# A change to a kernel

A Trainium2 kernel in raw Bass for eight cores. Each change is traced through the code before it is run; then its result is given, and at the end why.

## The inputs

From the reference program:

~~~python
D_MODEL = 1024
BATCH = 8
SEQ = 2048
DEPTH = 1
D_MIX = D_MODEL
D_REC = D_MIX // 2
D_ATT = D_MIX - D_REC
N_LRU_BLOCKS = 8
LRU_BLOCK = D_REC // N_LRU_BLOCKS
LRU_C = 8.0
CONV_WIDTH = 4
HEAD_DIM = 64
N_HEADS = D_ATT // HEAD_DIM
DILATED_PATTERNS = ((128, 1), (512, 4), (2048, 16))
ROPE_THETA = 10000.0
NORM_EPS = 1e-6
NEG_INF = -1e30
D_IN_PROJ = 2 * D_REC + 4 * D_ATT
SPLIT_IDX = (D_REC, 2 * D_REC, 2 * D_REC + D_ATT, 2 * D_REC + 2 * D_ATT, 2 * D_REC + 3 * D_ATT)
def setup_inputs(seed: int = 0) -> dict:
    key = jax.random.key(seed)
    ks = jax.random.split(key, 20)
    D = D_MODEL
    nrm = lambda k, shape, fan_in: jax.random.normal(k, shape, jnp.float32) * fan_in ** -0.5
    x = jax.random.normal(ks[0], (BATCH, SEQ, D), jnp.float32)
    c = jax.random.normal(ks[1], (BATCH, D), jnp.float32)
    offsets = jax.random.randint(ks[2], (BATCH, 1), 0, 4096, dtype=jnp.int32)
    positions = offsets + jnp.arange(SEQ, dtype=jnp.int32)[None, :]
    w_ada = nrm(ks[3], (DEPTH, D, 3 * D), D) * 0.5
    b_ada = 0.02 * jax.random.normal(ks[4], (DEPTH, 3 * D), jnp.float32)
    norm_pre = 1.0 + 0.1 * jax.random.normal(ks[5], (DEPTH, D), jnp.float32)
    norm_post = 1.0 + 0.1 * jax.random.normal(ks[6], (DEPTH, D), jnp.float32)
    w_in = nrm(ks[7], (DEPTH, D, D_IN_PROJ), D)
    conv_w = nrm(ks[8], (DEPTH, CONV_WIDTH, D_REC), CONV_WIDTH)
    conv_b = 0.02 * jax.random.normal(ks[9], (DEPTH, D_REC), jnp.float32)
    w_rg_a = nrm(ks[10], (DEPTH, N_LRU_BLOCKS, LRU_BLOCK, LRU_BLOCK), LRU_BLOCK)
    b_rg_a = 0.02 * jax.random.normal(ks[11], (DEPTH, D_REC), jnp.float32)
    w_rg_x = nrm(ks[12], (DEPTH, N_LRU_BLOCKS, LRU_BLOCK, LRU_BLOCK), LRU_BLOCK)
    b_rg_x = 0.02 * jax.random.normal(ks[13], (DEPTH, D_REC), jnp.float32)
    a_c = jax.random.uniform(ks[14], (DEPTH, D_REC), jnp.float32, 0.9, 0.999)
    a_base = a_c ** (1.0 / LRU_C)
    lru_lambda = jnp.log(a_base) - jnp.log1p(-a_base)
    norm_rec = 1.0 + 0.1 * jax.random.normal(ks[15], (DEPTH, D_REC), jnp.float32)
    norm_att = 1.0 + 0.1 * jax.random.normal(ks[16], (DEPTH, D_ATT), jnp.float32)
    w_out = nrm(ks[17], (DEPTH, D_MIX, D), D_MIX)
    return {'x': x, 'c': c, 'positions': positions, 'w_ada': w_ada, 'b_ada': b_ada,
            'norm_pre': norm_pre, 'norm_post': norm_post, 'w_in': w_in, 'conv_w': conv_w,
            'conv_b': conv_b, 'w_rg_a': w_rg_a, 'b_rg_a': b_rg_a, 'w_rg_x': w_rg_x,
            'b_rg_x': b_rg_x, 'lru_lambda': lru_lambda, 'norm_rec': norm_rec,
            'norm_att': norm_att, 'w_out': w_out}
~~~

## The kernel

This version passes the check below. Parts that the changes do not touch are left out, as marked.

~~~python
import contextlib
import numpy as np
import concourse.bass as bass
import concourse.mybir as mybir
from concourse.ap import AP
from concourse.bass_utils import run_bass_kernel_spmd
F32 = mybir.dt.float32
BF16 = mybir.dt.bfloat16
I32 = mybir.dt.int32
ALU = mybir.AluOpType
AF = mybir.ActivationFunctionType
D = 1024
S = 2048
NB = 16
EPS = 1e-6
PI = float(np.pi)
def view(ap, dims, off=0):
    return AP(ap.tensor, ap.offset + off, [list(ap.ap[0])] + [list(d) for d in dims])
class Sems:
    def __init__(self, nc, st):
        self.nc, self.st, self.made = nc, st, {}
    def __call__(self, name):
        if name not in self.made:
            self.made[name] = self.st.enter_context(self.nc.semaphore(name))
        return self.made[name]
PP_C, PP_NPRE, PP_CONVW, PP_CONVB, PP_BA, PP_BX, PP_LAM, PP_NREC, PP_NATT, PP_INVF, PP_BSH, PP_BSC = 0, 8, 16, 32, 36, 40, 44, 48, 52, 56, 88, 96
NPP = 104
SM_SC, SM_G1, SM_SHIFT, SM_C4, SM_N4, SM_N8, SM_SS, SM_STD, SM_RSTD = 0, 8, 16, 24, 28, 32, 36, 52, 68
SM_CARRY, SM_ONE, SM_SSP, SM_STDP, SM_RSTDP, SM_POSF, SM_SP, SM_HB, SM_LNH = 84, 88, 96, 112, 128, 144, 160, 164, 172
FILL = [[("q", 2 * s), ("v", 2 * s), ("q", 2 * s + 1), ("v", 2 * s + 1)] for s in range(8)]
# ... lines 31 to 34 left out
NS = 16
QK = [f for slot in FILL for f in slot if f[0] in "qk"]
QKI = {f: i for i, f in enumerate(QK)}
XN_SLOT = {0: 1, 2: 2, 4: 3}
XT_SLOT = {1: 1, 3: 2, 5: 3}
GN_SLOT = 11
PROJ = [(s, p) for s in range(NS) for p in range(2 + len(FILL[s]))]
PROJI = {sp: n for n, sp in enumerate(PROJ)}
def build_program():
    nc = bass.Bass("TRN2", target_bir_lowering=False)
    x_d = nc.dram_tensor("x", [S, D], F32, kind="ExternalInput").ap()
    pp_d = nc.dram_tensor("pp", [128, NPP], F32, kind="ExternalInput").ap()
    pos_d = nc.dram_tensor("pos", [128, NB], I32, kind="ExternalInput").ap()
    wada_d = nc.dram_tensor("w_ada", [D, 3 * D], F32, kind="ExternalInput").ap()
    rows_d = nc.dram_tensor("rows", [1, 4 * D], F32, kind="ExternalInput").ap()
    wlru_d = nc.dram_tensor("w_lru", [8 * 128, D], F32, kind="ExternalInput").ap()
    watt_d = nc.dram_tensor("w_att", [4 * 128, 4 * D], F32, kind="ExternalInput").ap()
    wout_d = nc.dram_tensor("w_out", [D, D], F32, kind="ExternalInput").ap()
    wbd_d = nc.dram_tensor("wbd", [128, 8 * 128], F32, kind="ExternalInput").ap()
    mask_d = nc.dram_tensor("maskT", [128, 256], F32, kind="ExternalInput").ap()
    vscr_d = nc.dram_tensor("vscr", [S, 512], BF16, kind="Internal").ap()
    out_d = nc.dram_tensor("out", [S, D], F32, kind="ExternalOutput").ap()
    NW = 53000
    with contextlib.ExitStack() as st:
        big = st.enter_context(nc.sbuf_tensor("big", [128, NW], F32))
        ps = st.enter_context(nc.psum_tensor("ps", [128, 4096], F32))
        sem = Sems(nc, st)
        def bank(b, lo=0, hi=512, p0=0, p1=128):
            return ps[p0:p1, b * 512 + lo:b * 512 + hi]
        def bank16(b, p0=0, p1=128):
            return ps[p0:p1, b * 512:(b + 1) * 512].bitcast(BF16)
        cur = [0]
        def alloc(nwords):
            o = cur[0]
            cur[0] += nwords
            assert cur[0] <= NW, cur[0]
            return o
        def f32v(off, n, p0=0, p1=128):
            return big[p0:p1, off:off + n]
        def b16v(off, n, p0=0, p1=128):
            return big[p0:p1, off:off + n // 2].bitcast(BF16)
# ... lines 76 to 87 left out
        maskT = b16v(o_mask, 256)
# ... lines 89 to 91 left out
        ones32 = f32v(o_ones32, 128)
# ... lines 93 to 95 left out
        def smc(c0, n=1):
            return sm[:, c0:c0 + n]
        def ppc(c0, n=1):
            return pp[:, c0:c0 + n]
        o_hT = alloc(8 * S // 2)
# ... lines 101 to 109 left out
        WX = [b16v(o_WX + g * 2048, 8 * 512).rearrange("p (c k n) -> p c k n", c=4, k=8) for g in range(2)]
        WA = [b16v(o_WA + g * 2048, 8 * 512).rearrange("p (k n) -> p k n", k=8) for g in range(2)]
        W_OF = {"v": WA[0], "q": WA[1], "k": WA[0], "g": WA[1]}
        cosF = f32v(o_cs, NB * 32)
        sinS = f32v(o_cs + NB * 32, NB * 64)
        XA = [f32v(o_LT + cj * 516, 516) for cj in range(4)]
# ... lines 116 to 118 left out
        SGA = [b16v(o_t + 1024 + i * 256, 512) for i in range(3)]
        SQ = [b16v(o_t + 1792 + i * 256, 512) for i in range(4)]
        RBC = f32v(o_t + 2816, 512)
        QR = [b16v(o_t + 3328 + i * 256, 512) for i in range(2)]
        A2 = [f32v(o_t + 3840 + i * 512, 512) for i in range(2)]
        o_R = o_yT + 4096
        XC, II, RR, AA = [[f32v(o_R + (2 * g + i) * 512, 512) for i in range(2)] for g in range(4)]
        QT = b16v(o_QT, 4 * S).rearrange("p (j t) -> p j t", j=4)
        KT = b16v(o_KT, 4 * S).rearrange("p (j t) -> p j t", j=4)
# ... lines 128 to 130 left out
        wada_sl = [f32v(o, 2048) for o in o_wada]
        acc = f32v(o_R, 2048)
# ... lines 133 to 139 left out
        mask32 = f32v(o_mask32, 256)
        posi = big[:, o_ang + 2048:o_ang + 2048 + NB].bitcast(I32)
        ANG = f32v(o_ang, 512)
        KI = big[:, o_ang + 512:o_ang + 1024].bitcast(I32)
        KF = f32v(o_ang + 1024, 512)
        SN = f32v(o_ang + 1536, 512)
# ... lines 146 to 160 left out
        LD = [f32v(o_LD + s * 512, 512) for s in range(2)]
        TN = f32v(o_TN, 512)
        YB4 = [f32v(o_YB + s * 512, 512) for s in range(4)]
        SQ4 = [b16v(o_SQ + s * 256, 512) for s in range(4)]
        RB = f32v(o_RB, 512)
        TRI_LE = maskT[:, 0:128]
        TRI_GE = maskT[:, 128:256]
# ... lines 168 to 172 left out
        def before(s):
            return [QKI[f] for f in FILL[s - 1][2:] if f[0] in "qk"] if s >= 1 else []
        def here(s):
            return [QKI[f] for f in FILL[s][:2] if f[0] in "qk"] if s < NS else []
        def pbank(s, p):
            return bank(2 + PROJI[s, p] % 4)
        def gate_bank(s, g):
            return g if s < NS - 1 else 6 + g
        def projection_read(n):
            s, p = PROJ[n]
            if p < 2:
                return ("a_xa", s + 1) if p == 0 else ("a_ga", s + 1)
            kind, i = FILL[s][p - 2]
            if kind == "v":
                return "a_v", i + 1
            if kind == "g":
                return "a_gb", i + 1
            return "v_rot", 2 * QKI[kind, i] + 2
        TR = [("x", 0, 0), ("x", 0, 1)]
# ... lines 192 to 198 left out
        TRI = {u: i for i, u in enumerate(TR)}
        TRI["x", 0, 2], TRI["x", 0, 3] = -6, -5
        def tr_bank(u):
            return 6 + TRI[u] % 2 if TRI[u] >= 0 else 6 + TRI[u]
        def transpose_read(u):
            if u[0] == "x":
                return [("v_hT" if u[2] % 2 else "a_hT", 4 * u[1] + 2 * (u[2] // 2) + 2)]
            if u[0] == "gn":
                return [("v_gnb", u[1] + 1)]
            return [("a_qk", u[1] + 1)]
        items = [(c, j, k) for c in range(4) for j in range(4) for k in range(5) if not (c == 0 and k == 3)]
        NI = len(items)
# ... lines 211 to 245 left out
            else:
                for r in range(16):
                    mm.append((bank(bN, r, 512, r0, r1)[:, ::16], V3[:, r, h, :], Pt[pt][:, a, 32 * r:32 * r + 32], "N"))
                    mm.append((bank(bD, r, 512, r0, r1)[:, ::16], ones64, Pt[pt][:, a, 32 * r:32 * r + 32], "D"))
            return mm
        block = st.enter_context(nc.Block())
        @block.sync
        def _(sp):
            sp.dma_start(out=pp, in_=pp_d).then_inc(sem("ld_pp"), 16)
            def ld_ada(kc):
                sp.dma_start(out=wada_sl[kc], in_=wada_d[kc * 128:(kc + 1) * 128, 0:2 * D]).then_inc(sem("ld_wada%d" % kc), 16)
            def ld_x(blk):
                if blk >= 4:
                    sp.wait_ge(sem("v_xn"), blk - 3)
                sp.dma_start(out=xs[blk % 4], in_=x_d[blk * 128:(blk + 1) * 128, :]).then_inc(sem("ld_x%d" % (blk % 4)), 16)
            ld_ada(0)
            sp.dma_start(out=posi, in_=pos_d).then_inc(sem("ld_pos"), 16)
            ld_x(0)
            sp.dma_start(out=mask32, in_=mask_d).then_inc(sem("ld_mask"), 16)
            for t in range(1, 4):
                ld_ada(t)
                ld_x(t)
            for t in range(4, 8):
                ld_ada(t)
            sp.dma_start(out=wbd.rearrange("p g m -> p (g m)"), in_=wbd_d).then_inc(sem("ld_wbd"), 16)
            for t in range(4, NB):
                ld_x(t)
            sp.wait_ge(sem("v_xn"), NB)
            for kc in range(8):
                if kc >= 2:
                    sp.wait_ge(sem("v_accg"), kc - 1)
                sp.dma_start(out=wg_sl[kc % 2], in_=wada_d[kc * 128:(kc + 1) * 128, 2 * D:3 * D]).then_inc(sem("ld_wg%d" % (kc % 2)), 16)
            for i in range(2):
                sp.wait_ge(sem("v_accg"), 7 + i)
                sp.dma_start(out=wg_sl[i], in_=AP(rows_d.tensor, (2 + i) * D, [[0, 128], [1, D]])).then_inc(sem("ld_wg%d" % i), 16)
            sp.wait_ge(sem("a_v"), NB)
            sp.dma_start(out=vscr_d.rearrange("(b p) e -> p b e", p=128), in_=V1.rearrange("p b h m -> p b (h m)")).then_inc(sem("st_vscr"), 16)
            sp.wait_ge(sem("st_vscr"), 16)
            sp.wait_ge(sem("t_ga"), NS)
            sp.dma_start(out=V2.rearrange("p (n r) h m -> p n (r h m)", n=4),
                         in_=vscr_d.rearrange("(n i r) e -> i n (r e)", n=4, r=4)).then_inc(sem("ld_v2"), 16)
            sp.wait_ge(sem("t_gb"), 16)
            sp.dma_start(out=V3.rearrange("p b h m -> p b (h m)").rearrange("p b e -> p (b e)"),
                         in_=vscr_d.rearrange("(i r) e -> i (r e)", r=16)).then_inc(sem("ld_v3"), 16)
            sp.wait_ge(sem("t_s"), NI)
            for t in range(NB + 2):
                if t < NB:
                    if t >= 4:
                        sp.wait_ge(sem("p_add"), t - 3)
                    sp.dma_start(out=xs5[t % 4], in_=x_d[t * 128:(t + 1) * 128, :]).then_inc(sem("ld_xr%d" % (t % 4)), 16)
                blk = t - 2
                if blk >= 0:
                    sp.wait_ge(sem("p_add"), blk + 1)
                    sp.dma_start(out=out_d[blk * 128:(blk + 1) * 128, :], in_=T5[blk % 4]).then_inc(sem("st_out%d" % (blk % 4)), 16)
            for s in range(4):
                sp.wait_ge(sem("st_out%d" % s), 16 * (NB // 4))
        @block.gpsimd
        def _(pool):
            def load_x(g, cj):
                r0 = (g * 4 + cj) * 128
                pool.dma_start(out=WX[g][:, cj].rearrange("p k n -> p (k n)"), in_=wlru_d[r0:r0 + 128, :]).then_inc(sem("ld_p%s%d" % ("xg"[g], cj)), 16)
            def load_w(kind):
                r0 = "vqkg".index(kind) * 128
                pool.dma_start(out=W_OF[kind].rearrange("p k n -> p (k n)"), in_=watt_d[r0:r0 + 128, :]).then_inc(sem("ld_w" + kind), 16)
            c = sem("p_const")
            pool.memset(sm, 0.0).then_inc(c, 1)
            pool.wait_ge(c, 1)
            pool.memset(smc(SM_LNH), float(np.log(0.5))).then_inc(c, 1)
            pool.memset(ones32, 1.0).then_inc(c, 1)
            pool.memset(ident32, 0.0).then_inc(c, 1)
            pool.wait_ge(c, 4)
            pool.affine_select(out=ident32, in_=ident32, pattern=[[-1, 128]], compare_op=ALU.not_equal, fill=1.0,
                               base=0, channel_multiplier=1).then_inc(c, 1)
            pool.memset(onesb, 1.0).then_inc(c, 1)
            pool.memset(ones64, 1.0).then_inc(c, 1)
            pool.wait_ge(sem("ld_wada4"), 16)
            load_x(0, 0)
            load_x(1, 0)
            pool.wait_ge(sem("ld_wada6"), 16)
            load_w("v")
            load_w("q")
            for cj in range(1, 4):
                load_x(0, cj)
                load_x(1, cj)
            pool.wait_ge(sem("v_acc"), 8)
            for cj in range(4):
                pool.memset(XA[cj][:, 0:4], 0.0).then_inc(sem("p_xa0"), 1)
            def tail(s):
                X = XA[s % 4]
                pool.wait_ge(sem("v_conv"), 4 * s + 4)
                pool.tensor_copy(out=X[:, 1:4], in_=X[:, 513:516]).then_inc(sem("p_tail"), 1)
            for s in range(NS):
                if s == 7:
                    pool.wait_ge(sem("t_v"), NB)
# ... lines 340 to 358 left out
            for blk in range(NB):
                s = blk % 4
                pool.wait_ge(sem("v_t5"), blk + 1)
                pool.wait_ge(sem("ld_xr%d" % s), 16 * (blk // 4 + 1))
                pool.tensor_tensor(out=T5[s], in0=T5[s], in1=xs5[s], op=ALU.add).then_inc(sem("p_add"), 1)
        @block.tensor
        def _(pe):
            def turn(n):
                if n >= 4:
                    name, v = projection_read(n - 4)
                    pe.wait_ge(sem(name), v)
                return bank(2 + n % 4)
            def tr_turn(u):
                if TRI[u] >= 2:
                    for name, v in transpose_read(TR[TRI[u] - 2]):
                        pe.wait_ge(sem(name), v)
                return tr_bank(u)
            def x_transpose(tc, p):
                pe.wait_ge(sem("v_xn"), 4 * tc + 4)
                pb = bank16(tr_turn(("x", tc, p)))
                for b in range(4):
                    for kk in range(2):
                        ins = pe.transpose(out=pb[:, kk * 512 + b * 128:kk * 512 + (b + 1) * 128],
                                           in_=xn[b][:, (2 * p + kk) * 128:(2 * p + kk + 1) * 128], identity=ident)
                ins.then_inc(sem("t_xT"), 1)
            def ada_columns():
                pe.wait_ge(sem("v_acc"), 8)
                pe.wait_ge(sem("p_const"), 3)
                for i in range(16):
                    ins = pe.matmul(bank(5, i, i + 1), lhsT=acc[:, i * 128:(i + 1) * 128], rhs=ones32[:, 0:1], start=True, stop=True)
                ins.then_inc(sem("t_modc"), 1)
            def modulated(tc):
                pe.wait_ge(sem("a_hT"), 4 * tc + 4)
                pe.wait_ge(sem("v_hT"), 4 * tc + 4)
            def in_proj(g, s):
                tc, cj = s // 4, s % 4
                if s < 4:
                    pe.wait_ge(sem("ld_p%s%d" % ("xg"[g], cj)), 16)
                if cj == 0:
                    modulated(tc)
                o = turn(PROJI[s, g])
                for kc in range(8):
                    ins = pe.matmul(o, lhsT=WX[g][:, cj, kc, :], rhs=hT[:, kc, tc * 512:(tc + 1) * 512], start=(kc == 0), stop=(kc == 7))
                ins.then_inc(sem("t_ga" if g else "t_xa"), 1)
            def fill(s, p):
                kind, i = FILL[s][p]
                W_ = W_OF[kind]
                if i == 0:
                    pe.wait_ge(sem("ld_w" + kind), 16)
                if kind in "vq":
                    modulated(i // 4)
                o = turn(PROJI[s, 2 + p])
                if kind == "g":
                    cj, tc = i // 4, i % 4
                    for kc in range(8):
                        ins = pe.matmul(o, lhsT=W_[:, kc, cj * 128:(cj + 1) * 128], rhs=hT[:, kc, tc * 512:(tc + 1) * 512],
                                        start=(kc == 0), stop=(kc == 7))
                    ins.then_inc(sem("t_gb"), 1)
                else:
                    for kc in range(8):
                        ins = pe.matmul(o, lhsT=hT[:, kc, i * 128:(i + 1) * 128], rhs=W_[:, kc, :], start=(kc == 0), stop=(kc == 7))
                    ins.then_inc(sem("t_v" if kind == "v" else "t_qk"), 1)
            def qk_transpose(i):
                pe.wait_ge(sem("v_qr"), i + 1)
                pb = bank16(tr_turn(("qk", i)))
                for j in range(4):
                    ins = pe.transpose(out=pb[:, j * 128:(j + 1) * 128], in_=QR[i % 2][:, j * 128:(j + 1) * 128], identity=ident)
                ins.then_inc(sem("t_qT"), 1)
            def gates(s):
                cj = s % 4
                pe.wait_ge(sem("v_conv"), 4 * s + 4)
                for g in range(2):
                    if s == NS - 1:
                        pe.wait_ge(sem("a_qk"), len(QK))
                    elif s >= 1:
                        pe.wait_ge(sem("a_ri"), 2 * (s - 1) + g + 1)
                    if g == 0 and s >= 6 and (s - 6) % 4 == 0:
                        pe.wait_ge(sem("a_rbc"), 2 * ((s - 6) // 4) + 1)
                    pe.matmul(bank(gate_bank(s, g)), lhsT=wbd[:, g * 4 + cj, :], rhs=XC[s % 2], start=True, stop=True).then_inc(sem("t_gate"), 1)
            def lru_ss(tc, b):
                pe.wait_ge(sem("a_sq"), 4 * tc + 4)
                pe.wait_ge(sem("a_ri"), 2 * (4 * tc + 5) + 1 if b == 0 else 2 * NS)
                for cj in range(4):
                    ins = pe.matmul(bank(b), lhsT=onesb, rhs=SQ[cj], start=(cj == 0), stop=(cj == 3))
                ins.then_inc(sem("t_ss"), 1)
            def gate_sum(h):
                pe.wait_ge(sem("v_accg"), 8)
                pe.matmul(bank(tr_turn(("gn", h))), lhsT=ones32, rhs=gn_bc[:, h * 512:(h + 1) * 512], start=True, stop=True).then_inc(sem("t_gn"), 1)
            pe.wait_ge(sem("v_const"), 1)
            for p in range(4):
                x_transpose(0, p)
            ada_columns()
            pe.wait_ge(sem("ld_wbd"), 16)
            for s in range(NS):
                if s >= 1:
                    gates(s - 1)
                if s < NS:
                    in_proj(0, s)
                    in_proj(1, s)
                    for p in range(2):
                        if s in XT_SLOT:
# ... lines 460 to 476 left out
            def scores(i):
# ... lines 478 to 486 left out
                for idx in range(len(sp[0])):
                    for a in range(2):
                        (lh, rh, lo, hi) = sp[a][idx]
                        ins = pe.matmul(bank(sb_ + a, lo, hi), lhsT=lh, rhs=rh, start=True, stop=True)
                ins.then_inc(sem("t_s"), 1)
            def values(i):
                c, j, kind = items[i]
# ... lines 494 to 512 left out
                for idx in range(len(mms[0])):
                    for a in range(2):
                        (of, lh, rh, what) = mms[a][idx]
                        ins = pe.matmul(of, lhsT=lh, rhs=rh, start=fresh[what, a], stop=False, skip_group_check=True)
                        fresh[what, a] = False
                ins.then_inc(sem("t_pv"), 1)
            def att_ss(i):
                c, j, kind = items[i]
                if kind != 4 or j != 3:
                    return
                pe.wait_ge(sem("p_sqs"), 4 * c + 4)
                for jj in range(4):
                    ins = pe.matmul(bank(7), lhsT=onesb, rhs=SQ4[jj], start=(jj == 0), stop=(jj == 3))
                ins.then_inc(sem("t_ssb"), 1)
            pe.wait_ge(sem("a_qk"), len(QK))
            pe.wait_ge(sem("v_gnb"), 2)
# ... lines 529 to 541 left out
            for blk in range(NB):
# ... lines 543 to 545 left out
                for h in range(2):
                    for ec in range(8):
                        ins = pe.matmul(bank(b0 + h), lhsT=yT[:, ec, blk * 128:(blk + 1) * 128], rhs=woutb[:, ec, h * 512:(h + 1) * 512],
                                        start=(ec == 0), stop=(ec == 7))
                ins.then_inc(sem("t_out"), 1)
        @block.scalar
        def _(act):
            act.wait_ge(sem("ld_pp"), 16)
            act.wait_ge(sem("p_const"), 2)
            act.activation(out=smc(SM_SC, 8), in_=ppc(PP_C, 8), func=AF.Silu).then_inc(sem("a_sc"), 1)
            act.activation(out=smc(SM_SP, 4), in_=ppc(PP_LAM, 4), func=AF.Exp, scale=-1.0).then_inc(sem("a_sp"), 1)
            act.wait_ge(sem("a_sp"), 1)
            act.activation(out=smc(SM_SP, 4), in_=smc(SM_SP, 4), func=AF.Ln, bias=1.0).then_inc(sem("a_sp"), 1)
            def x_square(tc, bs):
                if tc >= 1:
                    act.wait_ge(sem("t_xT"), 4 * tc)
                for b in bs:
                    act.wait_ge(sem("ld_x%d" % b), 16 * (tc + 1))
                    act.activation(out=xn[b], in_=xs[b], func=AF.Square, accum_out=smc(SM_SS + 4 * tc + b)).then_inc(sem("a_ss"), 1)
            def x_rstd(tc):
                act.wait_ge(sem("a_ss"), 4 * tc + 4)
                act.activation(out=smc(SM_STD + 4 * tc, 4), in_=smc(SM_SS + 4 * tc, 4), func=AF.Ln, scale=1.0 / D, bias=EPS).then_inc(sem("a_std"), 1)
                act.wait_ge(sem("a_std"), tc + 1)
                act.activation(out=smc(SM_RSTD + 4 * tc, 4), in_=smc(SM_STD + 4 * tc, 4), func=AF.Exp, scale=-0.5).then_inc(sem("a_rstd"), 1)
            def hT_even(tc, ps_):
                for p in ps_:
                    act.wait_ge(sem("t_xT"), 4 * tc + p + 1)
                    for kk in range(2):
                        kc = 2 * p + kk
                        act.activation(out=hT[:, kc, tc * 512:(tc + 1) * 512], in_=bank16(tr_bank(("x", tc, p)))[:, kk * 512:(kk + 1) * 512],
                                       func=AF.Identity, scale=smc(SM_G1 + kc), bias=smc(SM_SHIFT + kc)).then_inc(sem("a_hT"), 1)
            x_square(0, range(4))
            x_rstd(0)
            act.wait_ge(sem("v_ang"), 9)
            act.activation(out=SN, in_=ANG, func=AF.Sin).then_inc(sem("a_sin"), 1)
            act.wait_ge(sem("v_g1"), 3)
            hT_even(0, (0, 2))
            act.wait_ge(sem("v_ang"), 14)
            act.wait_ge(sem("v_trig"), 2)
            act.activation(out=SN, in_=ANG, func=AF.Sin).then_inc(sem("a_sin"), 1)
            def evac_xa(s):
                X = XA[s % 4]
                act.wait_ge(sem("t_xa"), s + 1)
                if s < 4:
                    act.wait_ge(sem("p_xa0"), 4)
                else:
                    act.wait_ge(sem("p_tail"), s - 3)
                act.activation(out=X[:, 4:516], in_=pbank(s, 0), func=AF.Copy).then_inc(sem("a_xa"), 1)
            def silu_ga(s):
                act.wait_ge(sem("t_ga"), s + 1)
                if s >= 3:
                    act.wait_ge(sem("v_y"), s - 2)
                act.activation(out=SGA[s % 3], in_=pbank(s, 1), func=AF.Silu).then_inc(sem("a_ga"), 1)
            def lru_gates(s):
                cj = s % 4
                act.wait_ge(sem("t_gate"), 2 * s + 1)
                if s >= 2:
                    act.wait_ge(sem("v_y"), s - 1)
                act.activation(out=RR[s % 2], in_=bank(gate_bank(s, 0)), func=AF.Tanh, scale=0.5, bias=smc(SM_HB + cj)).then_inc(sem("a_ri"), 1)
                act.wait_ge(sem("t_gate"), 2 * s + 2)
                act.activation(out=II[s % 2], in_=bank(gate_bank(s, 1)), func=AF.Tanh, scale=0.5, bias=smc(SM_HB + 4 + cj)).then_inc(sem("a_ri"), 1)
            def lru_decay(s):
                cj = s % 4
                act.wait_ge(sem("a_ri"), 2 * s + 1)
                if s >= 2:
                    act.wait_ge(sem("v_scan"), s - 1)
                act.activation(out=AA[s % 2], in_=RR[s % 2], func=AF.Exp, scale=smc(SM_N4 + cj), bias=smc(SM_N4 + cj)).then_inc(sem("a_aa"), 1)
                act.activation(out=A2[s % 2], in_=RR[s % 2], func=AF.Exp, scale=smc(SM_N8 + cj), bias=smc(SM_N8 + cj)).then_inc(sem("a_a2"), 1)
            def lru_tanh(s):
                cj = s % 4
                act.wait_ge(sem("a_ri"), 2 * s + 1)
                if s < NS - 1:
                    act.wait_ge(sem("a_a2"), s + 1)
                act.activation(out=RR[s % 2] if s < NS - 1 else T2, in_=RR[s % 2], func=AF.Tanh, scale=smc(SM_C4 + cj), bias=smc(SM_C4 + cj)).then_inc(sem("a_tt"), 1)
            def lru_sqrt(s):
                B = A2[s % 2]
                act.wait_ge(sem("v_a2"), s + 1)
                act.activation(out=B, in_=B, func=AF.Ln).then_inc(sem("a_ln"), 1)
                act.wait_ge(sem("a_ln"), 2 * s + 1)
                act.activation(out=B, in_=B, func=AF.Exp, scale=0.5, bias=smc(SM_LNH)).then_inc(sem("a_ln"), 1)
            def lru_square(s):
                tc, cj = s // 4, s % 4
                act.wait_ge(sem("v_y"), s + 1)
                if tc >= 1:
                    act.wait_ge(sem("t_ss"), tc)
                act.activation(out=SQ[cj], in_=yT[:, cj, tc * 512:(tc + 1) * 512], func=AF.Square).then_inc(sem("a_sq"), 1)
            def lru_rstd(tc, b):
                act.wait_ge(sem("t_ss"), tc + 1)
                if tc >= 1:
                    act.wait_ge(sem("v_yT"), 4 * tc)
                act.activation(out=RBC, in_=bank(b), func=AF.Ln, scale=1.0 / 512, bias=EPS).then_inc(sem("a_rbc"), 1)
                act.wait_ge(sem("a_rbc"), 2 * tc + 1)
                act.activation(out=RBC, in_=RBC, func=AF.Exp, scale=-0.5).then_inc(sem("a_rbc"), 1)
            def evac_v(s, ps_):
                for p in ps_:
                    kind, blk = FILL[s][p]
                    if kind == "v":
                        act.wait_ge(sem("t_v"), blk + 1)
                        act.activation(out=V1[:, blk].rearrange("p h m -> p (h m)"), in_=pbank(s, 2 + p), func=AF.Copy).then_inc(sem("a_v"), 1)
            def silu_gb(s, ps_):
                for p in ps_:
                    kind, i = FILL[s][p]
                    if kind == "g":
                        cj, tc = i // 4, i % 4
                        act.wait_ge(sem("t_gb"), i + 1)
                        act.wait_ge(sem("v_xn"), NB)
                        if i >= 8:
                            act.wait_ge(sem("v_gnb"), 4)
                        act.activation(out=sgb[:, cj, tc * 512:(tc + 1) * 512], in_=pbank(s, 2 + p), func=AF.Silu).then_inc(sem("a_gb"), 1)
            def evac_qk(i):
                kind, blk = QK[i]
                act.wait_ge(sem("t_qT"), i + 1)
                act.activation(out=(QT if kind == "q" else KT)[:, :, blk * 128:(blk + 1) * 128],
                               in_=bank16(tr_bank(("qk", i)))[:, 0:512].rearrange("p (j t) -> p j t", j=4), func=AF.Copy).then_inc(sem("a_qk"), 1)
# ... lines 660 to 700 left out
            def att_exp(i):
                pt = i % 5
                sb_ = (i % 2) * 2
                act.wait_ge(sem("t_s"), i + 1)
                if i >= 5:
                    act.wait_ge(sem("t_pv"), i - 4)
                act.activation(out=Pt[pt], in_=view(ps[:, sb_ * 512:sb_ * 512 + 1], [[512, 2], [1, 512]]), func=AF.Exp,
                               scale=0.125).then_inc(sem("a_e"), 1)
            def att_recip(i):
                c, j, kind = items[i]
                if kind != 4:
                    return
                pair = c * 4 + j
                par = pair % 2
                act.wait_ge(sem("t_pv"), i + 1)
                if pair >= 2:
                    act.wait_ge(sem("v_tn"), pair - 1)
                act.activation(out=LD[par], in_=bank(5 + 2 * par), func=AF.Ln).then_inc(sem("a_ld"), 1)
                act.wait_ge(sem("a_ld"), 2 * pair + 1)
                act.activation(out=LD[par], in_=LD[par], func=AF.Exp, scale=-1.0).then_inc(sem("a_ld"), 1)
            def att_rms(i):
                c, j, kind = items[i]
                if kind != 4 or j != 3:
                    return
                act.wait_ge(sem("t_ssb"), c + 1)
                if c >= 1:
                    act.wait_ge(sem("v_yb"), 4 * c)
                act.activation(out=RB, in_=bank(7), func=AF.Ln, scale=1.0 / 512, bias=EPS).then_inc(sem("a_rb"), 1)
                act.wait_ge(sem("a_rb"), 2 * c + 1)
                act.activation(out=RB, in_=RB, func=AF.Exp, scale=-0.5).then_inc(sem("a_rb"), 1)
# ... lines 731 to 750 left out
                b0 = (blk % 2) * 2
                act.wait_ge(sem("t_out"), blk + 1)
                act.activation(out=junk5, in_=ps[:, b0 * 512:b0 * 512 + 1024], func=AF.Square, accum_out=smc(SM_SSP + blk)).then_inc(sem("a_ssp"), 1)
                act.wait_ge(sem("a_ssp"), blk + 1)
                act.activation(out=smc(SM_STDP + blk), in_=smc(SM_SSP + blk), func=AF.Sqrt, scale=1.0 / D, bias=EPS).then_inc(sem("a_stdp"), 1)
        @block.vector
        def _(dve):
            dve.wait_ge(sem("p_const"), 5)
            dve.tensor_copy(out=ident, in_=ident32).then_inc(sem("v_const"), 1)
            dve.wait_ge(sem("ld_mask"), 16)
            dve.tensor_copy(out=maskT, in_=mask32).then_inc(sem("v_const"), 1)
            dve.wait_ge(sem("a_sp"), 2)
            for c0, f in ((SM_C4, 4.0), (SM_N4, -4.0), (SM_N8, -8.0)):
                dve.tensor_scalar(out=smc(c0, 4), in0=smc(SM_SP, 4), scalar1=f, scalar2=None, op0=ALU.mult).then_inc(sem("v_c8"), 1)
            dve.tensor_scalar(out=smc(SM_HB, 8), in0=ppc(PP_BA, 8), scalar1=0.5, scalar2=None, op0=ALU.mult).then_inc(sem("v_c8"), 1)
            def x_norm(tc):
                dve.wait_ge(sem("a_rstd"), tc + 1)
                for b in range(4):
                    dve.tensor_scalar(out=xn[b], in0=xs[b], scalar1=smc(SM_RSTD + 4 * tc + b), scalar2=None, op0=ALU.mult).then_inc(sem("v_xn"), 1)
            def ada_sum(kc):
                dve.wait_ge(sem("ld_wada%d" % kc), 16)
                if kc == 0:
                    dve.wait_ge(sem("a_sc"), 1)
                    dve.tensor_scalar(out=acc, in0=wada_sl[0], scalar1=smc(SM_SC), scalar2=None, op0=ALU.mult).then_inc(sem("v_acc"), 1)
                else:
                    dve.wait_ge(sem("v_acc"), kc)
                    dve.scalar_tensor_tensor(out=acc, in0=wada_sl[kc], scalar=smc(SM_SC + kc), in1=acc, op0=ALU.mult, op1=ALU.add).then_inc(sem("v_acc"), 1)
            def hT_odd(tc, ps_):
                for p in ps_:
                    dve.wait_ge(sem("t_xT"), 4 * tc + p + 1)
                    for kk in range(2):
                        kc = 2 * p + kk
                        dve.tensor_scalar(out=hT[:, kc, tc * 512:(tc + 1) * 512], in0=bank16(tr_bank(("x", tc, p)))[:, kk * 512:(kk + 1) * 512],
                                          scalar1=smc(SM_G1 + kc), scalar2=smc(SM_SHIFT + kc), op0=ALU.mult, op1=ALU.add).then_inc(sem("v_hT"), 1)
            for kc in range(3):
                ada_sum(kc)
            ada_sum(3)
            x_norm(0)
            for kc in range(4, 8):
                ada_sum(kc)
            ang = sem("v_ang")
            C1 = 6.28125
            C2 = 2.0 * np.pi - 6.28125
            dve.wait_ge(sem("ld_pos"), 16)
            dve.tensor_copy(out=smc(SM_POSF, NB), in_=posi).then_inc(sem("v_posf"), 1)
            dve.wait_ge(sem("ld_pp"), 16)
            dve.wait_ge(sem("v_posf"), 1)
            dve.tensor_tensor(out=ANG.rearrange("p (b f) -> p b f", b=NB), in0=view(smc(SM_POSF, NB), [[1, NB], [0, 32]]),
                              in1=view(ppc(PP_INVF, 32), [[0, NB], [1, 32]]), op=ALU.mult).then_inc(ang, 1)
            dve.wait_ge(ang, 1)
            dve.tensor_scalar(out=KI, in0=ANG, scalar1=1.0 / (2 * PI), scalar2=None, op0=ALU.mult).then_inc(ang, 1)
            dve.wait_ge(ang, 2)
            dve.tensor_copy(out=KF, in_=KI).then_inc(ang, 1)
            dve.wait_ge(ang, 3)
            dve.scalar_tensor_tensor(out=ANG, in0=KF, scalar=-C1, in1=ANG, op0=ALU.mult, op1=ALU.add).then_inc(ang, 1)
            dve.wait_ge(ang, 4)
            dve.scalar_tensor_tensor(out=ANG, in0=KF, scalar=-float(C2), in1=ANG, op0=ALU.mult, op1=ALU.add).then_inc(ang, 1)
            def wrap(n):
                dve.wait_ge(ang, n)
                dve.tensor_scalar(out=KF, in0=ANG, scalar1=PI, scalar2=-2 * PI, op0=ALU.is_gt, op1=ALU.mult).then_inc(ang, 1)
                dve.wait_ge(ang, n + 1)
                dve.tensor_tensor(out=ANG, in0=ANG, in1=KF, op=ALU.add).then_inc(ang, 1)
                dve.wait_ge(ang, n + 2)
                dve.tensor_scalar(out=KF, in0=ANG, scalar1=-PI, scalar2=2 * PI, op0=ALU.is_lt, op1=ALU.mult).then_inc(ang, 1)
                dve.wait_ge(ang, n + 3)
                dve.tensor_tensor(out=ANG, in0=ANG, in1=KF, op=ALU.add).then_inc(ang, 1)
            wrap(5)
            dve.wait_ge(sem("t_modc"), 1)
            dve.tensor_tensor(out=smc(SM_SHIFT, 8), in0=bank(5, 0, 8), in1=ppc(PP_BSH, 8), op=ALU.add).then_inc(sem("v_g1"), 1)
            dve.scalar_tensor_tensor(out=smc(SM_G1, 8), in0=bank(5, 8, 16), scalar=1.0, in1=ppc(PP_BSC, 8), op0=ALU.add, op1=ALU.add).then_inc(sem("v_g1"), 1)
            dve.wait_ge(sem("v_g1"), 2)
            dve.tensor_tensor(out=smc(SM_G1, 8), in0=smc(SM_G1, 8), in1=ppc(PP_NPRE, 8), op=ALU.mult).then_inc(sem("v_g1"), 1)
            dve.wait_ge(sem("v_g1"), 3)
            hT_odd(0, (1, 3))
            dve.wait_ge(sem("a_sin"), 1)
            dve.tensor_scalar(out=sinS3[:, :, 0:32], in0=sin3, scalar1=-1.0, scalar2=None, op0=ALU.mult).then_inc(sem("v_trig"), 1)
            dve.tensor_copy(out=sinS3[:, :, 32:64], in_=sin3).then_inc(sem("v_trig"), 1)
            dve.tensor_scalar(out=ANG, in0=ANG, scalar1=PI / 2, scalar2=None, op0=ALU.add).then_inc(ang, 1)
            wrap(10)
            dve.wait_ge(sem("a_sin"), 2)
            dve.tensor_copy(out=cosF, in_=SN).then_inc(sem("v_trig"), 1)
            def conv(s):
                cj = s % 4
                X, C_ = XA[cj], XC[s % 2]
                dve.wait_ge(sem("a_xa"), s + 1)
                if s >= 2:
                    dve.wait_ge(sem("t_gate"), 2 * (s - 1))
                    dve.wait_ge(sem("v_u"), 2 * (s - 2) + 1)
                dve.tensor_scalar(out=C_, in0=X[:, 4:516], scalar1=ppc(PP_CONVW + cj * 4 + 3), scalar2=ppc(PP_CONVB + cj),
                                  op0=ALU.mult, op1=ALU.add).then_inc(sem("v_conv"), 1)
                for n, k in enumerate((2, 1, 0)):
                    dve.wait_ge(sem("v_conv"), 4 * s + n + 1)
                    dve.scalar_tensor_tensor(out=C_, in0=X[:, 1 + k:513 + k], scalar=ppc(PP_CONVW + cj * 4 + k), in1=C_,
                                             op0=ALU.mult, op1=ALU.add).then_inc(sem("v_conv"), 1)
            def lru_input(s):
                TT = RR[s % 2] if s < NS - 1 else T2
                dve.wait_ge(sem("a_tt"), s + 1)
                dve.wait_ge(sem("a_a2"), s + 1)
                dve.scalar_tensor_tensor(out=A2[s % 2], in0=A2[s % 2], scalar=1.0, in1=TT, op0=ALU.add, op1=ALU.mult).then_inc(sem("v_a2"), 1)
                dve.wait_ge(sem("v_a2"), s + 1)
                dve.wait_ge(sem("a_ri"), 2 * s + 2)
                dve.scalar_tensor_tensor(out=TT, in0=II[s % 2], scalar=1.0, in1=XC[s % 2], op0=ALU.add, op1=ALU.mult).then_inc(sem("v_u"), 1)
            def lru_scan(s):
                tc, cj = s // 4, s % 4
                TT, H = RR[s % 2] if s < NS - 1 else T2, II[s % 2]
# ... lines 856 to 861 left out
                dve.tensor_tensor_scan(out=H, data0=AA[s % 2], data1=TT, initial=0.0 if tc == 0 else smc(SM_CARRY + cj), op0=ALU.mult,
                                       op1=ALU.add).then_inc(sem("v_scan"), 1)
                dve.wait_ge(sem("v_scan"), s + 1)
                dve.tensor_copy(out=smc(SM_CARRY + cj), in_=H[:, 511:512]).then_inc(sem("v_carry"), 1)
# ... lines 866 to 870 left out
            def lru_norm(tc):
                dve.wait_ge(sem("a_rbc"), 2 * tc + 2)
                for cj in range(4):
                    y = yT[:, cj, tc * 512:(tc + 1) * 512]
                    dve.scalar_tensor_tensor(out=y, in0=y, scalar=ppc(PP_NREC + cj), in1=RBC, op0=ALU.mult, op1=ALU.mult).then_inc(sem("v_yT"), 1)
            def rotary(i):
                kind, blk = QK[i]
# ... lines 878 to 891 left out
                if i >= 2:
                    dve.wait_ge(sem("t_qT"), i - 1)
                dve.tensor_tensor(out=QR[i % 2], in0=T1, in1=T2, op=ALU.add).then_inc(sem("v_qr"), 1)
            def gate_part(kc):
                dve.wait_ge(sem("ld_wg%d" % (kc % 2)), 16 * (kc // 2 + 1))
                if kc == 0:
                    dve.tensor_scalar(out=gn_bc, in0=wg_sl[0], scalar1=smc(SM_SC), scalar2=None, op0=ALU.mult).then_inc(sem("v_accg"), 1)
                else:
                    dve.wait_ge(sem("v_accg"), kc)
                    dve.scalar_tensor_tensor(out=gn_bc, in0=wg_sl[kc % 2], scalar=smc(SM_SC + kc), in1=gn_bc, op0=ALU.mult, op1=ALU.add).then_inc(sem("v_accg"), 1)
            def gate_row():
                for h in range(2):
                    g = gn_bc[:, h * 512:(h + 1) * 512]
                    dve.wait_ge(sem("t_gn"), h + 1)
                    dve.wait_ge(sem("ld_wg0"), 80)
                    dve.tensor_tensor(out=g, in0=bank(tr_bank(("gn", h))), in1=wg_sl[0][:, h * 512:(h + 1) * 512], op=ALU.add).then_inc(sem("v_gnb"), 1)
                for h in range(2):
                    g = gn_bc[:, h * 512:(h + 1) * 512]
                    dve.wait_ge(sem("v_gnb"), h + 1)
                    dve.wait_ge(sem("ld_wg1"), 80)
                    dve.tensor_tensor(out=g, in0=g, in1=wg_sl[1][:, h * 512:(h + 1) * 512], op=ALU.mult).then_inc(sem("v_gnb"), 1)
# ... lines 913 to 936 left out
            def att_mask(i):
                c, j, kind = items[i]
                pt = i % 5
                if kind == 4:
                    mview = view(TRI_LE[:, 32 * c:32 * c + 1], [[0, 2], [0, 16], [1, 32]])
                    pv = Pt[pt].rearrange("p a (r i) -> p a r i", r=16)
                else:
                    mview = view((TRI_LE if kind in (0, 2) else TRI_GE)[:, 0:1], [[0, 2], [0, 4], [1, 128]])
                    pv = Pt[pt].rearrange("p a (u q) -> p a u q", u=4)
                dve.wait_ge(sem("a_e"), i + 1)
                dve.tensor_tensor(out=pv, in0=pv, in1=mview, op=ALU.mult).then_inc(sem("v_p"), 1)
            def att_norm(i):
                c, j, kind = items[i]
                if kind != 4:
                    return
                pair = c * 4 + j
                par = pair % 2
                dve.wait_ge(sem("a_ld"), 2 * pair + 2)
                if pair >= 1:
                    dve.wait_ge(sem("p_yb"), pair)
                dve.tensor_tensor(out=TN, in0=bank(4 + 2 * par), in1=LD[par], op=ALU.mult).then_inc(sem("v_tn"), 1)
            def att_rms(i):
                c, j, kind = items[i]
                if kind != 4 or j != 3:
                    return
                dve.wait_ge(sem("a_rb"), 2 * c + 2)
                dve.wait_ge(sem("v_y"), NS)
                for jj in range(4):
                    dve.scalar_tensor_tensor(out=yT[:, 4 + jj, c * 512:(c + 1) * 512], in0=YB4[jj], scalar=ppc(PP_NATT + jj), in1=RB,
                                             op0=ALU.mult, op1=ALU.mult).then_inc(sem("v_yb"), 1)
# ... lines 967 to 991 left out
_CACHE = {}
def kernel(x, c, positions, w_ada, b_ada, norm_pre, norm_post, w_in, conv_w, conv_b,
           w_rg_a, b_rg_a, w_rg_x, b_rg_x, lru_lambda, norm_rec, norm_att, w_out):
    x = np.asarray(x, np.float32)
    B = x.shape[0]
# ... lines 997 to 1004 left out
        for cj in range(4):
# ... lines 1006 to 1011 left out
    maskT = np.concatenate([(pidx <= q128), (pidx >= q128)], axis=1).astype(np.float32)
# ... lines 1013 to 1041 left out
~~~

## The check

Each version is built for the chip and then run in the instruction-level simulator with its race detector on. The run must end, and the outputs must be finite and agree with the reference within bounds. A version can fail by a data race, a semaphore race, a deadlock, NaN or inf, wrong values, a read of memory that it has not written, or a refusal by the build. The simulator fills memory that was never written with NaN and refuses most reads of bytes that still belong to an earlier tile.

## Change 1, to the kernel above

~~~diff
--- before.py
+++ after.py
@@ -252,21 +252,21 @@
         @block.sync
         def _(sp):
             sp.dma_start(out=pp, in_=pp_d).then_inc(sem("ld_pp"), 16)
-            def ld_ada(kc):
-                sp.dma_start(out=wada_sl[kc], in_=wada_d[kc * 128:(kc + 1) * 128, 0:2 * D]).then_inc(sem("ld_wada%d" % kc), 16)
+            def ld_ada(h, kc):
+                sp.dma_start(out=wada_sl[kc][:, h * D:(h + 1) * D], in_=wada_d[kc * 128:(kc + 1) * 128, h * D:(h + 1) * D]).then_inc(sem("ld_wada%d" % kc), 16)
             def ld_x(blk):
                 if blk >= 4:
                     sp.wait_ge(sem("v_xn"), blk - 3)
                 sp.dma_start(out=xs[blk % 4], in_=x_d[blk * 128:(blk + 1) * 128, :]).then_inc(sem("ld_x%d" % (blk % 4)), 16)
-            ld_ada(0)
             sp.dma_start(out=posi, in_=pos_d).then_inc(sem("ld_pos"), 16)
-            ld_x(0)
-            sp.dma_start(out=mask32, in_=mask_d).then_inc(sem("ld_mask"), 16)
-            for t in range(1, 4):
-                ld_ada(t)
+            for t in range(4):
+                ld_ada(0, t)
                 ld_x(t)
             for t in range(4, 8):
-                ld_ada(t)
+                ld_ada(0, t)
+            for t in range(8):
+                ld_ada(1, t)
+            sp.dma_start(out=mask32, in_=mask_d).then_inc(sem("ld_mask"), 16)
             sp.dma_start(out=wbd.rearrange("p g m -> p (g m)"), in_=wbd_d).then_inc(sem("ld_wbd"), 16)
             for t in range(4, NB):
                 ld_x(t)
@@ -318,16 +318,17 @@
                                base=0, channel_multiplier=1).then_inc(c, 1)
             pool.memset(onesb, 1.0).then_inc(c, 1)
             pool.memset(ones64, 1.0).then_inc(c, 1)
-            pool.wait_ge(sem("ld_wada4"), 16)
+            pool.wait_ge(sem("ld_wada5"), 16)
             load_x(0, 0)
             load_x(1, 0)
-            pool.wait_ge(sem("ld_wada6"), 16)
+            pool.wait_ge(sem("ld_wada3"), 32)
+            load_w("q")
+            pool.wait_ge(sem("ld_wada6"), 32)
             load_w("v")
-            load_w("q")
             for cj in range(1, 4):
                 load_x(0, cj)
                 load_x(1, cj)
-            pool.wait_ge(sem("v_acc"), 8)
+            pool.wait_ge(sem("v_acc"), 16)
             for cj in range(4):
                 pool.memset(XA[cj][:, 0:4], 0.0).then_inc(sem("p_xa0"), 1)
             def tail(s):
@@ -381,11 +382,11 @@
                         ins = pe.transpose(out=pb[:, kk * 512 + b * 128:kk * 512 + (b + 1) * 128],
                                            in_=xn[b][:, (2 * p + kk) * 128:(2 * p + kk + 1) * 128], identity=ident)
                 ins.then_inc(sem("t_xT"), 1)
-            def ada_columns():
-                pe.wait_ge(sem("v_acc"), 8)
+            def ada_columns(h):
+                pe.wait_ge(sem("v_acc"), 8 * h + 8)
                 pe.wait_ge(sem("p_const"), 3)
-                for i in range(16):
-                    ins = pe.matmul(bank(5, i, i + 1), lhsT=acc[:, i * 128:(i + 1) * 128], rhs=ones32[:, 0:1], start=True, stop=True)
+                for i in range(8):
+                    ins = pe.matmul(bank(4 + h, i, i + 1), lhsT=acc[:, h * D + i * 128:h * D + (i + 1) * 128], rhs=ones32[:, 0:1], start=True, stop=True)
                 ins.then_inc(sem("t_modc"), 1)
             def modulated(tc):
                 pe.wait_ge(sem("a_hT"), 4 * tc + 4)
@@ -394,10 +395,12 @@
                 tc, cj = s // 4, s % 4
                 if s < 4:
                     pe.wait_ge(sem("ld_p%s%d" % ("xg"[g], cj)), 16)
-                if cj == 0:
+                if cj == 0 and s > 0:
                     modulated(tc)
                 o = turn(PROJI[s, g])
                 for kc in range(8):
+                    if s == 0 and g == 0 and kc % 2 == 0:
+                        pe.wait_ge(sem("v_hT" if kc % 4 else "a_hT"), 2 * (kc // 4) + 2)
                     ins = pe.matmul(o, lhsT=WX[g][:, cj, kc, :], rhs=hT[:, kc, tc * 512:(tc + 1) * 512], start=(kc == 0), stop=(kc == 7))
                 ins.then_inc(sem("t_ga" if g else "t_xa"), 1)
             def fill(s, p):
@@ -447,7 +450,8 @@
             pe.wait_ge(sem("v_const"), 1)
             for p in range(4):
                 x_transpose(0, p)
-            ada_columns()
+            ada_columns(0)
+            ada_columns(1)
             pe.wait_ge(sem("ld_wbd"), 16)
             for s in range(NS):
                 if s >= 1:
@@ -574,15 +578,15 @@
                         kc = 2 * p + kk
                         act.activation(out=hT[:, kc, tc * 512:(tc + 1) * 512], in_=bank16(tr_bank(("x", tc, p)))[:, kk * 512:(kk + 1) * 512],
                                        func=AF.Identity, scale=smc(SM_G1 + kc), bias=smc(SM_SHIFT + kc)).then_inc(sem("a_hT"), 1)
-            x_square(0, range(4))
-            x_rstd(0)
             act.wait_ge(sem("v_ang"), 9)
             act.activation(out=SN, in_=ANG, func=AF.Sin).then_inc(sem("a_sin"), 1)
-            act.wait_ge(sem("v_g1"), 3)
-            hT_even(0, (0, 2))
             act.wait_ge(sem("v_ang"), 14)
             act.wait_ge(sem("v_trig"), 2)
             act.activation(out=SN, in_=ANG, func=AF.Sin).then_inc(sem("a_sin"), 1)
+            x_square(0, range(4))
+            x_rstd(0)
+            act.wait_ge(sem("v_g1"), 3)
+            hT_even(0, (0, 2))
             def evac_xa(s):
                 X = XA[s % 4]
                 act.wait_ge(sem("t_xa"), s + 1)
@@ -757,8 +761,6 @@
         def _(dve):
             dve.wait_ge(sem("p_const"), 5)
             dve.tensor_copy(out=ident, in_=ident32).then_inc(sem("v_const"), 1)
-            dve.wait_ge(sem("ld_mask"), 16)
-            dve.tensor_copy(out=maskT, in_=mask32).then_inc(sem("v_const"), 1)
             dve.wait_ge(sem("a_sp"), 2)
             for c0, f in ((SM_C4, 4.0), (SM_N4, -4.0), (SM_N8, -8.0)):
                 dve.tensor_scalar(out=smc(c0, 4), in0=smc(SM_SP, 4), scalar1=f, scalar2=None, op0=ALU.mult).then_inc(sem("v_c8"), 1)
@@ -767,14 +769,16 @@
                 dve.wait_ge(sem("a_rstd"), tc + 1)
                 for b in range(4):
                     dve.tensor_scalar(out=xn[b], in0=xs[b], scalar1=smc(SM_RSTD + 4 * tc + b), scalar2=None, op0=ALU.mult).then_inc(sem("v_xn"), 1)
-            def ada_sum(kc):
-                dve.wait_ge(sem("ld_wada%d" % kc), 16)
+            def ada_sum(h, kc):
+                a = acc[:, h * D:(h + 1) * D]
+                w = wada_sl[kc][:, h * D:(h + 1) * D]
+                dve.wait_ge(sem("ld_wada%d" % kc), 16 * (h + 1))
                 if kc == 0:
                     dve.wait_ge(sem("a_sc"), 1)
-                    dve.tensor_scalar(out=acc, in0=wada_sl[0], scalar1=smc(SM_SC), scalar2=None, op0=ALU.mult).then_inc(sem("v_acc"), 1)
+                    dve.tensor_scalar(out=a, in0=w, scalar1=smc(SM_SC), scalar2=None, op0=ALU.mult).then_inc(sem("v_acc"), 1)
                 else:
-                    dve.wait_ge(sem("v_acc"), kc)
-                    dve.scalar_tensor_tensor(out=acc, in0=wada_sl[kc], scalar=smc(SM_SC + kc), in1=acc, op0=ALU.mult, op1=ALU.add).then_inc(sem("v_acc"), 1)
+                    dve.wait_ge(sem("v_acc"), 8 * h + kc)
+                    dve.scalar_tensor_tensor(out=a, in0=w, scalar=smc(SM_SC + kc), in1=a, op0=ALU.mult, op1=ALU.add).then_inc(sem("v_acc"), 1)
             def hT_odd(tc, ps_):
                 for p in ps_:
                     dve.wait_ge(sem("t_xT"), 4 * tc + p + 1)
@@ -782,12 +786,6 @@
                         kc = 2 * p + kk
                         dve.tensor_scalar(out=hT[:, kc, tc * 512:(tc + 1) * 512], in0=bank16(tr_bank(("x", tc, p)))[:, kk * 512:(kk + 1) * 512],
                                           scalar1=smc(SM_G1 + kc), scalar2=smc(SM_SHIFT + kc), op0=ALU.mult, op1=ALU.add).then_inc(sem("v_hT"), 1)
-            for kc in range(3):
-                ada_sum(kc)
-            ada_sum(3)
-            x_norm(0)
-            for kc in range(4, 8):
-                ada_sum(kc)
             ang = sem("v_ang")
             C1 = 6.28125
             C2 = 2.0 * np.pi - 6.28125
@@ -815,20 +813,33 @@
                 dve.wait_ge(ang, n + 3)
                 dve.tensor_tensor(out=ANG, in0=ANG, in1=KF, op=ALU.add).then_inc(ang, 1)
             wrap(5)
-            dve.wait_ge(sem("t_modc"), 1)
-            dve.tensor_tensor(out=smc(SM_SHIFT, 8), in0=bank(5, 0, 8), in1=ppc(PP_BSH, 8), op=ALU.add).then_inc(sem("v_g1"), 1)
-            dve.scalar_tensor_tensor(out=smc(SM_G1, 8), in0=bank(5, 8, 16), scalar=1.0, in1=ppc(PP_BSC, 8), op0=ALU.add, op1=ALU.add).then_inc(sem("v_g1"), 1)
-            dve.wait_ge(sem("v_g1"), 2)
-            dve.tensor_tensor(out=smc(SM_G1, 8), in0=smc(SM_G1, 8), in1=ppc(PP_NPRE, 8), op=ALU.mult).then_inc(sem("v_g1"), 1)
-            dve.wait_ge(sem("v_g1"), 3)
-            hT_odd(0, (1, 3))
+            ada_sum(0, 0)
+            ada_sum(0, 1)
             dve.wait_ge(sem("a_sin"), 1)
             dve.tensor_scalar(out=sinS3[:, :, 0:32], in0=sin3, scalar1=-1.0, scalar2=None, op0=ALU.mult).then_inc(sem("v_trig"), 1)
             dve.tensor_copy(out=sinS3[:, :, 32:64], in_=sin3).then_inc(sem("v_trig"), 1)
             dve.tensor_scalar(out=ANG, in0=ANG, scalar1=PI / 2, scalar2=None, op0=ALU.add).then_inc(ang, 1)
             wrap(10)
+            for kc in range(2, 6):
+                ada_sum(0, kc)
             dve.wait_ge(sem("a_sin"), 2)
             dve.tensor_copy(out=cosF, in_=SN).then_inc(sem("v_trig"), 1)
+            for kc in range(6, 8):
+                ada_sum(0, kc)
+            x_norm(0)
+            for kc in range(8):
+                ada_sum(1, kc)
+                if kc == 3:
+                    dve.wait_ge(sem("t_modc"), 1)
+                    dve.tensor_tensor(out=smc(SM_SHIFT, 8), in0=bank(4, 0, 8), in1=ppc(PP_BSH, 8), op=ALU.add).then_inc(sem("v_g1"), 1)
+            dve.wait_ge(sem("t_modc"), 2)
+            dve.scalar_tensor_tensor(out=smc(SM_G1, 8), in0=bank(5, 0, 8), scalar=1.0, in1=ppc(PP_BSC, 8), op0=ALU.add, op1=ALU.add).then_inc(sem("v_g1"), 1)
+            dve.wait_ge(sem("v_g1"), 2)
+            dve.tensor_tensor(out=smc(SM_G1, 8), in0=smc(SM_G1, 8), in1=ppc(PP_NPRE, 8), op=ALU.mult).then_inc(sem("v_g1"), 1)
+            dve.wait_ge(sem("v_g1"), 3)
+            hT_odd(0, (1, 3))
+            dve.wait_ge(sem("ld_mask"), 16)
+            dve.tensor_copy(out=maskT, in_=mask32).then_inc(sem("v_const"), 1)
             def conv(s):
                 cj = s % 4
                 X, C_ = XA[cj], XC[s % 2]
~~~

### Trace

1. Hunks in order.
   - sync: `ld_ada(h, kc)` loads D columns of a w_ada row block into half of `wada_sl[kc]`; each `ld_wada<kc>` now gets 16 twice. The mask load moves later.
   - gpsimd: waits become `ld_wada5`>=16, `ld_wada3`>=32, `ld_wada6`>=32; "q" is loaded before "v"; `v_acc`>=16 guards the XA memsets.
   - tensor: `ada_columns(h)` writes bank 4+h, columns 0..7; `t_modc` reaches 2. `in_proj(0, 0)` waits per kc pair.
   - scalar: both Sins precede `x_square(0)`, `x_rstd(0)` and `hT_even(0)`.
   - vector: `ada_sum(h, kc)` works on halves; angle work comes first, the sums are interleaved, and SHIFT, G1 and the mask copy move.

2. Shapes and addresses of the halves. For h=0 the destination is words 0..1023 of slot kc, and for h=1 words 1024..2047; the source columns match. Both sides are [128, 1024] fp32. The two halves are disjoint, so the bytes do not collide. This part closes.

3. Semaphores of the halves: which increments can meet the first wait? The SP queue issues `ld_ada(0, t)` and `ld_x(t)` for t=0..3, then `ld_ada(0, 4..7)`, then `ld_ada(1, 0..7)`. For blk<4 `ld_x` has no wait, and nothing else in that stretch waits. So `ld_ada(1, 0)` is issued with no regard to whether `ld_ada(0, 0)` has landed. Both carry `.then_inc(sem("ld_wada%d" % kc), 16)` on the same name.
   - First trip: `ada_sum(0, 0)` waits `ld_wada0`>=16, with a possible total of 32.
   - Middle trip: `ada_sum(0, 5)` waits `ld_wada5`>=16, with both DMAs possibly in flight.
   - Last: `ada_sum(0, 7)` waits `ld_wada7`>=16; `ld_ada(0, 7)` and `ld_ada(1, 7)` have seven other issues between them.
   
   The Trainium skill's DMA page says completion is not FIFO per issuing engine, that the count is made of per-engine +1 writes, and that two DMAs in flight sharing a semaphore can meet the earlier threshold from a mix of both. With 9 engines done on the first half and 7 on the second, the wait passes while parts of `wada_sl[kc][:, 0:D]` have not landed.

4. Could some wait still separate the two? The candidate is a dependency from the first wait to the second issue. `ada_sum(0, kc)` increments `v_acc`, but SP never waits on `v_acc`; its first wait is `v_xn` in `ld_x(4)`, after all sixteen w_ada issues. Pool's `ld_wada` waits hold back only Pool. No line orders the second increment after the wait at 16. The question stays open as a fault: the wait at 16 can be met by increments of different DMAs.

5. Contrast with the other reused DMA semaphores. Among the loads, `ld_x<s>` is reissued after `v_xn`>=blk-3, the norm that consumed the previous load; `ld_wg<i>` after `v_accg`; `ld_xr<s>` after `p_add`. In each, an earlier full count precedes the next issue. The waits at 32 are also sound, since 32 is the whole total of the semaphore. Only the waits at 16 are exposed: the eight h=0 sums and Pool's `ld_wada5`>=16, the latter with no data read behind it.

6. Accumulation counts. `v_acc` goes 1..8 for h=0 and 9..16 for h=1. `ada_sum(1, 1)` waits 8+1=9, the count after `ada_sum(1, 0)`; `ada_sum(1, 7)` waits 15. `ada_columns(0)` waits 8 and reads `acc` words 0..1023 while DVE writes words 1024..2047, which are disjoint. `ada_columns(1)` waits 16. Counts close.

7. Bank use. The x transposes of tc=0 use TRI 0, 1, -6, -5, so banks 6, 7, 0, 1. DVE reads bank 4 after `t_modc`>=1, and PE writes bank 5 only after `v_acc`>=16; those are different banks. `in_proj(0, 0)` is n=0 in bank 2, `in_proj(1, 0)` n=1 in bank 3. The first fill, n=2, takes bank 4: its kind is "q", so `modulated(0)` waits `a_hT`>=4 and `v_hT`>=4, both after the SHIFT and G1 reads. Banks close.

8. Per-kc waits in `in_proj(0, 0)`: kc=0 waits `a_hT`>=2, kc=2 `v_hT`>=2, kc=4 `a_hT`>=4, kc=6 `v_hT`>=4. hT_even yields kc 0,1 then 4,5; hT_odd 2,3 then 6,7. These match, and `in_proj(1, 0)` follows on PE after all four waits.

9. Deadlock by the new orders? DVE `wrap(5)` brings `v_ang` to 9; ACT runs Sin, `a_sin`=1; DVE writes sinS3 (`v_trig`=2), adds PI/2 (10), `wrap(10)` reaches 14; ACT runs the second Sin, `a_sin`=2; DVE copies cosF. ACT then squares and gives `a_rstd`=1; `x_norm(0)` gives `v_xn`=4; PE transposes, then `ada_columns(0)`, `t_modc`=1 for the DVE wait inside kc==3. `v_acc`=16 leads to `t_modc`=2. `v_g1` runs 1, 2, 3, and ACT waits 3. The chain ends with no cycle.

10. Moved mask. PE waits `v_const`>=1, still the `ident` copy. `maskT` is first read in `att_mask`, later on DVE. Where `o_mask32` lies is left out, so whether a later buffer overlays it cannot be settled here. The same holds for `o_wada` against `o_WX`/`o_WA`: Pool's new waits at load counts rest on addresses not printed.

11. Weighing. Steps 6 to 9 close on counts and banks. Step 3 does not: `ld_wada0..7` each carry two unordered 16-increments and a wait at 16. It is met at `ada_sum(0, 0)`, the earliest use, and is a property of the program rather than of one schedule. The stale data it could admit is secondary. A pass would need the checker to treat the two SP DMAs as completing in order, which the DMA page denies. The forecast is a semaphore race on `ld_wada`.

Verdict before the run: it fails with a semaphore race (chance of passing: 22 in 100).

### Result

The version failed with a semaphore race.

~~~text
SemaphoreRace: DVE (I-6134) waits for semaphore $102 ld_wada0 >= 16, which can be met by SP (I-48) (incremented it to 16) and also by SP (I-60) (incremented it to 32): on hardware the wait may pass after either.
~~~

## Trying a fix

Step 3 found this: I-6134 is `ada_sum(0, 0)` waiting for `ld_wada0` >= 16; I-48 is `ld_ada(0, 0)` and I-60 is `ld_ada(1, 0)`, reaching 32. Each half needs its own semaphore; delaying the second loads would defeat the early queueing. Pool's counts must follow.

~~~diff
--- before.py
+++ after.py
@@ -254,5 +254,5 @@
             sp.dma_start(out=pp, in_=pp_d).then_inc(sem("ld_pp"), 16)
             def ld_ada(h, kc):
-                sp.dma_start(out=wada_sl[kc][:, h * D:(h + 1) * D], in_=wada_d[kc * 128:(kc + 1) * 128, h * D:(h + 1) * D]).then_inc(sem("ld_wada%d" % kc), 16)
+                sp.dma_start(out=wada_sl[kc][:, h * D:(h + 1) * D], in_=wada_d[kc * 128:(kc + 1) * 128, h * D:(h + 1) * D]).then_inc(sem("ld_wad%s%d" % ("ab"[h], kc)), 16)
             def ld_x(blk):
                 if blk >= 4:
@@ -322,7 +322,7 @@
             load_x(0, 0)
             load_x(1, 0)
-            pool.wait_ge(sem("ld_wada3"), 32)
+            pool.wait_ge(sem("ld_wadb3"), 16)
             load_w("q")
-            pool.wait_ge(sem("ld_wada6"), 32)
+            pool.wait_ge(sem("ld_wadb6"), 16)
             load_w("v")
             for cj in range(1, 4):
@@ -773,5 +773,5 @@
                 a = acc[:, h * D:(h + 1) * D]
                 w = wada_sl[kc][:, h * D:(h + 1) * D]
-                dve.wait_ge(sem("ld_wada%d" % kc), 16 * (h + 1))
+                dve.wait_ge(sem("ld_wad%s%d" % ("ab"[h], kc)), 16)
                 if kc == 0:
                     dve.wait_ge(sem("a_sc"), 1)
~~~

Each of the sixteen loads now has a semaphore whose whole total is 16, so every `ada_sum` wait names one DMA, and Pool's three waits do too. Eight more semaphores are used. The remaining risk is a hidden race over `mask32`, whose copy now follows `hT_odd` while its address is not printed. Chance of passing: 80 in 100.

The patched version passed the check.

The pass confirms that the shared name was the fault and that no second one lay behind it; the patched version was not run on a chip. The patch cures it: each load's whole count is 16, and all sixteen stay queued without a wait. It gives up only eight more semaphores. The forecast's race over `mask32` was a guess at left-out addresses, and none was reported. No other printed place needs the same mending.

## Why change 1 failed

A wait on a shared DMA semaphore, if it is not for the total, speaks for one load only if no other load's unordered increments can help to meet it. Before the change each `ld_wada` name served one load, so 16 was its whole total and needed no order on SP.

The Trainium skill's DMA page gives the reason: with two DMAs in flight on one semaphore, early engine completions of the second can fill the count of the first. A chip can be harmed: the page reports stale partitions from this arithmetic on trn2, and here they would enter `acc`. Stale data in this kernel: not run.

The trace in hindsight. Steps 3 and 4 decided it. The result confirms them for `ld_wada0`; the other seven have the same form but the message does not name them.

Step 7 holds too: `FILL[0][0]` is ("q", 0), so `modulated(0)` keeps the first fill behind the SHIFT and G1 reads.

Step 10 left the overlays of `o_mask32` and `o_wada` open because the addresses are left out; the patched version keeps the moved mask and the Pool order and passed, so the simulator found no race there.

To carry over. When one DMA load is split in two, check that each part has its own semaphore, that the second is issued only after the first one's full count was waited for, or that every wait on the shared semaphore is for the total of both parts.
